# A change to a kernel

A Trainium2 kernel in raw Bass. Each change is traced through the code before it is run; then its result is given, and at the end why.

## The inputs

From the reference program:

~~~python
D_MODEL = 2048
BATCH = 1
SEQ = 256
DEPTH = 1
HEAD_DIM = 128
MIX_WIDTH = D_MODEL
N_HEADS_DIFF = MIX_WIDTH // (2 * HEAD_DIM)
N_HEADS_DIL = MIX_WIDTH // (2 * HEAD_DIM)
DIFF_QK_DIM = HEAD_DIM // 2
DIFF_WIDTH = N_HEADS_DIFF * HEAD_DIM
DIL_WIDTH = N_HEADS_DIL * HEAD_DIM
IN_COLS = 3 * DIFF_WIDTH + 3 * DIL_WIDTH
D_FF = 4 * D_MODEL
DILATION_CONFIGS = ((128, 1), (512, 4), (2048, 16))
BLOCK = 128
ROPE_THETA = 10000.0
LN_EPS = 1e-5
SUBLN_EPS = 1e-5
NEG = -1e30
DEEPNORM_ALPHA = (2.0 * DEPTH) ** 0.25
DEEPNORM_BETA = (8.0 * DEPTH) ** -0.25
kernel_name = "hymba_diffattn_dilated_sqrelu_deepnorm"
_drawn_inputs = setup_inputs
def setup_inputs(seed: int = 0) -> dict:
    key = jax.random.key(seed)
    ks = jax.random.split(key, 16)
    f32 = jnp.float32
    x = jax.random.normal(ks[0], (BATCH, SEQ, D_MODEL), f32)
    w_in = jax.random.normal(ks[1], (DEPTH, D_MODEL, IN_COLS), f32) * D_MODEL ** -0.5
    col_scale = jnp.concatenate([
        jnp.ones((2 * DIFF_WIDTH,), f32), jnp.full((DIFF_WIDTH,), DEEPNORM_BETA, f32),
        jnp.ones((2 * DIL_WIDTH,), f32), jnp.full((DIL_WIDTH,), DEEPNORM_BETA, f32)])
    w_in = w_in * col_scale
    lambda_q1 = 0.1 * jax.random.normal(ks[2], (DEPTH, DIFF_QK_DIM), f32)
    lambda_k1 = 0.1 * jax.random.normal(ks[3], (DEPTH, DIFF_QK_DIM), f32)
    lambda_q2 = 0.1 * jax.random.normal(ks[4], (DEPTH, DIFF_QK_DIM), f32)
    lambda_k2 = 0.1 * jax.random.normal(ks[5], (DEPTH, DIFF_QK_DIM), f32)
    subln_g = 1.0 + 0.02 * jax.random.normal(ks[6], (DEPTH, HEAD_DIM), f32)
    w_out = jax.random.normal(ks[7], (DEPTH, MIX_WIDTH, D_MODEL), f32) * (MIX_WIDTH ** -0.5 * DEEPNORM_BETA)
    ln1_g = 1.0 + 0.02 * jax.random.normal(ks[8], (DEPTH, D_MODEL), f32)
    ln1_b = 0.02 * jax.random.normal(ks[9], (DEPTH, D_MODEL), f32)
    w_ff1 = jax.random.normal(ks[10], (DEPTH, D_MODEL, D_FF), f32) * (D_MODEL ** -0.5 * DEEPNORM_BETA)
    w_ff2 = jax.random.normal(ks[11], (DEPTH, D_FF, D_MODEL), f32) * (D_FF ** -0.5 * DEEPNORM_BETA)
    ln2_g = 1.0 + 0.02 * jax.random.normal(ks[12], (DEPTH, D_MODEL), f32)
    ln2_b = 0.02 * jax.random.normal(ks[13], (DEPTH, D_MODEL), f32)
    return {"x": x, "w_in": w_in, "lambda_q1": lambda_q1, "lambda_k1": lambda_k1,
            "lambda_q2": lambda_q2, "lambda_k2": lambda_k2, "subln_g": subln_g,
            "w_out": w_out, "ln1_g": ln1_g, "ln1_b": ln1_b, "w_ff1": w_ff1,
            "w_ff2": w_ff2, "ln2_g": ln2_g, "ln2_b": ln2_b}
def setup_inputs(seed=0):
    import zlib
    import numpy as np
    out = dict(_drawn_inputs(seed))
    spreads = {}
    factors = {'lambda_k2': 6.302,
     'subln_g': 22.287,
     'ln1_g': 7.801,
     'ln1_b': 7.542,
     'ln2_g': 8.483,
     'ln2_b': 8.076}
    for name, (base, spread) in spreads.items():
        noise = np.random.default_rng([zlib.crc32(name.encode()), seed]).standard_normal(out[name].shape)
        drawn = base * np.exp(spread * noise) if base else spread * noise
        out[name] = __import__('jax').numpy.asarray(drawn.astype(out[name].dtype))
    for name, factor in factors.items():
        out[name] = (out[name] * factor).astype(out[name].dtype)
    return out
~~~

## The kernel

This version passes the check below. Parts that the changes do not touch are left out, as marked.

~~~python
import concourse.bass as bass
import numpy as np
from concourse import mybir
P = 128
F32 = mybir.dt.float32
F32R = mybir.dt.float32r
ALU = mybir.AluOpType
ACT = mybir.ActivationFunctionType
AX = mybir.AxisListType
SEQ, D_MODEL, D_FF, HEAD_DIM = 256, 2048, 8192, 128
TT = SEQ // P
HEADS = D_MODEL // HEAD_DIM
N_DIFF = HEADS // 2
HALF_DIM = HEAD_DIM // 2
KT = D_MODEL // P
KT_FF = D_FF // P
NC = 512
CHUNKS = D_MODEL // NC
CHUNKS_FF = D_FF // NC
KU = 2
SLOTS = 4
UPH = KT // KU
GROUPS = 4
PER_GROUP = HEADS // GROUPS
IN_CHUNKS = 3 * GROUPS
U_OUT = UPH * IN_CHUNKS
U_FF1 = U_OUT + UPH * CHUNKS
TPC = NC // P
WARM_UP = 10
SPARE = 2
BY_TOK = SLOTS + SPARE
PIECES = [(tt, c) for tt in range(TT) for c in range(CHUNKS)]
OUT_ORDER = ([(n, k) for n in range(2) for k in range(UPH - 2)]
             + [(n, k) for k in (UPH - 2, UPH - 1) for n in range(2)]
# ... lines 35 to 44 stand in the diff
for group in range(GROUPS):
    pairs = [(which, group, half) for half in range(2) for which in range(2)]
    IN_PLAN += [(2, group, 0)] + pairs if group == 0 else pairs + [(2, group, 0)]
IN_UNITS = [(c, k) for c, (which, group, half) in enumerate(IN_PLAN)
            for k in range(UPH if which == 2 else KT // KQ)]
CHUNK_END = [max(u for u, (c, k) in enumerate(IN_UNITS) if c == i) for i in range(len(IN_PLAN))]
ROPE_CHUNK = [i for i, (which, group, half) in enumerate(IN_PLAN) if which < 2]
VALUE_CHUNK = [i for i, (which, group, half) in enumerate(IN_PLAN) if which == 2]
ROPE_AFTER = [CHUNK_END[i] for i in ROPE_CHUNK]
VALUES_AFTER = [CHUNK_END[i] for i in VALUE_CHUNK]
FF_PARTS = ((0, 7), (7, 16))
FAST_CHUNKS = range(1, CHUNKS_FF - 1)
MIXED = CHUNKS_FF - 2
BLOCKS = [12 if c == MIXED else 11 if c in FAST_CHUNKS else 8 for c in range(CHUNKS_FF)]
HID_AT = [2 * sum(BLOCKS[FF_PARTS[c >= FF_PARTS[0][1]][0]:c]) for c in range(CHUNKS_FF)]
HALF = D_MODEL // 2
FF1_PART = UPH * FF_PARTS[0][1]
def pass_order(part, half):
    tiles = [t for c in range(*FF_PARTS[part]) for t in (TPC * c, TPC * c + 2)]
    fast = [t for t in tiles if t % TPC == 2 and t // TPC in FAST_CHUNKS]
    opens_plain = (part, half) == (1, 0)
    if opens_plain:
        fast.remove(TPC * MIXED + 2)
    plain = [t for t in tiles if t not in fast]
    order = plain[:2] if opens_plain else []
    for t, u in zip(fast, plain[len(order):]):
        order += [(t, True), u]
    order += [t for t in plain if t not in order]
    return [t if isinstance(t, tuple) else (t, False) for t in order]
PASSES = [(part, half) for part in range(2) for half in range(2)]
PAIRS = [(p, t) for p, (part, half) in enumerate(PASSES) for t, fast in pass_order(part, half)]
FAST = [fast for part, half in PASSES for t, fast in pass_order(part, half)]
PASS_START = [min(q for q, (of, t) in enumerate(PAIRS) if of == p) for p in range(len(PASSES))]
PASS_END = [max(q for q, (of, t) in enumerate(PAIRS) if of == p) + 1 for p in range(len(PASSES))]
NTH = [FAST[:q].count(FAST[q]) for q in range(len(PAIRS))]
FAST_END = [FAST[:end].count(True) for end in PASS_END]
# ... lines 81 to 90 left out
LAMBDA_INIT = 0.8 - 0.6
# ... lines 92 to 106 left out
    for at, dim in ((T_ROPE_A, HALF_DIM), (T_ROPE_B, HEAD_DIM)):
# ... lines 108 to 118 left out
    for at, added in ((T_MASK_A, np.where(causal, 0.0, NEG)),
                      (T_MASK_B, np.where(count > 0, np.log(np.maximum(count, 1)), NEG))):
# ... lines 121 to 124 left out
    return slice(0, P) if tt == 0 else slice(P, KEYS)
def hybrid_layer(nc, x, x_turned, w_in, lq1, lk1, lq2, lk2, subln_g, w_out, ln1_g, ln1_b, w_ff1, w_ff2,
                 ln2_g, ln2_b, table, out):
    base = -(-nc.sbuf_base // 64) * 64
    KB = 1024
    def at(name, shape, dtype, offset):
        return nc.alloc_sbuf_tensor_at(name, shape, dtype, offset=base + offset)
    w_raw = at("w_raw", [P, SLOTS, KU * NC], F32, 0)
    w_hi = at("w_hi", [P, SLOTS, KU * NC], F32R, 16 * KB)
    w_lo = at("w_lo", [P, SLOTS, KU * NC], F32R, 32 * KB)
    relu = at("relu", [P, TT, NC], F32, 48 * KB)
    hidden = at("hidden", [P, 12, P], F32, 48 * KB)
    mid = at("mid", [P, 2, NC], F32, 48 * KB)
    small = at("small", [P, 128], F32, 54 * KB)
    ident_t = at("ident_t", [P, P], F32, 54 * KB + 512)
    X0 = 55 * KB
    x1T = at("x1T", [P, KT, 2, SEQ], F32R, X0)
    x1T_hi, x1T_lo = x1T[:, :, 0, :], x1T[:, :, 1, :]
    H0 = X0 + 32 * KB
    hid = at("hid", [P, 97 * KB // 4], F32R, H0)
    zeros = at("zeros", [P, P], F32, H0)
    ln2_gb = at("ln2_gb", [P, 2, D_MODEL], F32, H0)
    mixT_hi = at("mixT_hi", [P, HEADS, SEQ], F32R, H0)
    mixT_lo = at("mixT_lo", [P, HEADS, SEQ], F32R, H0 + 16 * KB)
    xT = at("xT", [P, KT, 2, SEQ], F32R, H0 + 32 * KB)
    xT_hi, xT_lo = xT[:, :, 0, :], xT[:, :, 1, :]
    ln1_gb = at("ln1_gb", [P, 2, D_MODEL], F32, H0 + 64 * KB)
    side_hi = at("side_hi", [P, SLOTS, KU * NC], F32R, H0 + 32 * KB)
    side_lo = at("side_lo", [P, SLOTS, KU * NC], F32R, H0 + 48 * KB)
    side_raw = at("side_raw", [P, SLOTS, KU * NC], F32, H0 + 80 * KB)
    A0 = H0 + 80 * KB
    tables = at("tables", [P, T_COLS - P], F32, A0)
    qk_sum = at("qk_sum", [P, 2, SEQ], F32, A0 + 8 * KB)
    qk_rot = at("qk_rot", [P, 2, SEQ], F32, A0 + 10 * KB)
    qk_cos = at("qk_cos", [P, 2, SEQ], F32, A0 + 12 * KB)
# ... lines 160 to 166 stand in the diff
    E0 = H0 + 121 * KB
    sum_raw = at("sum_raw", [P, 4 * NC], F32, E0)
    sum_lo = at("sum_lo", [P, 4 * NC], F32R, E0)
    sum_hi = at("sum_hi", [P, 4 * NC], F32R, H0 + 97 * KB)
    last_hi = at("last_hi", [P, 4 * NC], F32R, X0 + 20 * KB)
    last_lo = at("last_lo", [P, 4 * NC], F32R, H0 + 16 * KB)
    last_raw = at("last_raw", [P, 4 * NC], F32, H0 + 24 * KB)
    own_hi = [at("own_hi0", [P, 3 * NC], F32R, H0 + 74 * KB), at("own_hi1", [P, 3 * NC], F32R, X0)]
    own_lo = [at("own_lo0", [P, 3 * NC], F32R, H0 + 80 * KB),
              at("own_lo1", [P, 3 * NC], F32R, X0 + 6 * KB)]
    more_raw = [at("more_raw0", [P, 4 * NC], F32, H0 + 89 * KB),
                at("more_raw1", [P, 4 * NC], F32, X0 + 12 * KB)]
    final_probs = at("final_probs", [P, KEYS], F32, 48 * KB)
    probsT = at("probsT", [P, KEYS], F32, 48 * KB + 1536)
    o_sb = at("o_sb", [P, TT, P], F32, 48 * KB + 3072)
    squares = at("squares", [P, TT, P], F32, A0 + 22 * KB)
# ... lines 183 to 189 stand in the diff
    subln_scaled, neg_lam, lam_sum, lam_exp = part(25, 1), part(26, 1), part(28, 2), part(30, 2)
    mean_var, inv_std, var_eps = part(32, 4), part(36, 2), part(38, 2)
    eps_sum = part(42, 2)
    stats = part(48, TT * CHUNKS * 6)
    lam_in = at("lam_in", [P, 4, HALF_DIM], F32, A0 + 23 * KB)
    lam_prod = at("lam_prod", [P, 2, HALF_DIM], F32, H0 + 64 * KB)
    spare_out_hi = at("spare_out_hi", [P, SPARE, KU * NC], F32R, X0 + 16 * KB)
    spare_lo = at("spare_lo", [P, SPARE, KU * NC], F32R, X0 + 24 * KB)
    def bank(name, first, count):
        return nc.alloc_psum_tensor(name, [P, count, NC], F32)
    low_ps, high_ps = bank("low_ps", 0, 2 * TT), bank("high_ps", 4, 2 * TT)
    proj_ps = [low_ps[:, 0:TT, :], low_ps[:, TT:2 * TT, :]]
    acc_ps = proj_ps[0]
    scores_ps = high_ps[:, 0:2, :]
    turn_ps, out_ps = high_ps[:, 2:3, :], high_ps[:, 3:4, :]
    piece_ps = [scores_ps[:, 0, :], scores_ps[:, 1, :], turn_ps[:, 0, :], out_ps[:, 0, :]]
    sems = {}
    def sem(name):
        sems[name] = nc.alloc_semaphore(name)
        return sems[name]
    w_loaded = [sem(f"w_loaded{s}") for s in range(SLOTS)]
    side_loaded = [sem(f"side_loaded{s}") for s in range(SLOTS)]
    side_rounded, side_split = sem("side_rounded"), sem("side_split")
    half_loaded = [sem(f"half_loaded{k}") for k in range(SLOTS)]
    half_rounded, half_split = sem("half_rounded"), sem("half_split")
    w_rounded, w_split, w_used = sem("w_rounded"), sem("w_split"), sem("w_used")
    ident_loaded, tables_loaded = sem("ident_loaded"), sem("tables_loaded")
    x_loaded = [sem(f"x_loaded{k}") for k in range(UPH)]
    lam_loaded, gb1_loaded, gb2_loaded = sem("lam_loaded"), sem("gb1_loaded"), sem("gb2_loaded")
    lam_mult, lam_summed, lam_exped, lam_ready = (
        sem("lam_mult"), sem("lam_summed"), sem("lam_exped"), sem("lam_ready"))
    powers_ready, zeroed = sem("powers_ready"), sem("zeroed")
    y1_loaded, x_rounded, x_split = sem("y1_loaded"), sem("x_rounded"), sem("x_split")
    turned, turn_rounded, turn_split = sem("turned"), sem("turn_rounded"), sem("turn_split")
    proj_done, v_copied = sem("proj_done"), sem("v_copied")
# ... lines 225 to 230 left out
    pv_done, squared = sem("pv_done"), sem("squared")
    mean_ready, root_ready, scale_ready = sem("mean_ready"), sem("root_ready"), sem("scale_ready")
    o_ready, o_turned = sem("o_ready"), sem("o_turned")
    mix_rounded, mix_split = sem("mix_rounded"), sem("mix_split")
# ... lines 235 to 278 left out
    def maps_of(h):
        return 2 if h < N_DIFF else 1
    def in_chunk(i):
        g, part = i // 3, i % 3
        return 6 * (g // 2) + 2 * part + g % 2
# ... lines 284 to 298 left out
    def sync_program(sp):
# ... lines 300 to 308 left out
        for u in range(UPH, U_OUT):
            load_in_unit(sp, u)
            if u in X_AT:
                cols = slice(X_AT.index(u) * KU * P, (X_AT.index(u) + 1) * KU * P)
# ... lines 313 to 347 left out
        for i, (tt, cols) in enumerate(LAST_PIECES):
# ... lines 349 to 360 left out
    def load_pair(sp, q):
        p, t = PAIRS[q]
        part, half = PASSES[p]
        if q == 0:
            sp.wait_ge(w_used, U_FF1 + UPH)
        elif q == LAST:
            sp.wait_ge(fast_used, 3 * (FAST_END[2] + LAST_AFTER))
            sp.wait_ge(plain_used, PLAIN_END[2] + LAST_AFTER)
        elif q in (1, 2, PART_END, PART_END + 1):
            sp.wait_ge(w_split, U_FF1 + UPH * FF_PARTS[part][1] - (2 if q in (1, PART_END) else 0))
        elif q == PART_END + 2:
            sp.wait_ge(plain_split, 2 * PLAIN_END[1])
        elif q == PART_END + 5:
            sp.wait_ge(w_used, U_FF1 + UPH * CHUNKS_FF)
        elif FAST[q - 3]:
# ... lines 376 to 381 left out
    def tensor_program(pe):
        def warm_up(count):
            for _ in range(count):
                pe.matmul(proj_ps[1][:, 0, 0:P], zeros[:, :], zeros[:, :], start=True, stop=True)
# ... lines 386 to 409 left out
        def products(u, k, left_hi, left_lo, acc, cols, kts, free=None, tok_done=None, tts=(0, 1),
# ... lines 411 to 415 left out
            for tt in tts:
                if free is not None and k == 0:
                    free(tt)
                slot = u % SLOTS if isinstance(u, int) else k % SLOTS
                ins = half_products(k, home or (w_hi, w_lo, slot), left_hi, left_lo, acc, cols,
                                    kts, tt)
                if tt == TT - 1:
                    ins.then_inc(w_used, 1)
                elif tok_done is not None and KU * (k + 1) == kts:
                    ins.then_inc(tok_done, 1)
        def tok_by_tok(unit, first, count, inside=None):
            for tt in range(TT):
                for k in range(first, first + count):
                    unit(k, tts=(tt,))
                    if inside and (tt, k) in inside:
                        inside[tt, k]()
        def score(h):
            if h == 0:
                pe.wait_ge(ident_loaded, 16)
            g, j = h // PER_GROUP, h % PER_GROUP
            pe.wait_ge(roped, 4 * g + 2 * (j // 2) + 2)
            width = P // maps_of(h)
            for m in range(maps_of(h)):
                rows = slice(m * width, (m + 1) * width)
                for tt in range(TT):
                    ins = pe.matmul(scores_ps[:, m, keys_of(tt)],
                                    qT[rows, g % 2, j, tt * P:(tt + 1) * P],
                                    kT[rows, g % 2, j, 0:(tt + 1) * P], start=True, stop=True)
            ins.then_inc(scores_done, 1)
        def turn_probs(h):
            pe.wait_ge(combined, h + 1)
            if h:
                pe.wait_ge(probsT_copied, h)
            for b in range(3):
                ins = pe.transpose(turn_ps[:, 0, b * P:(b + 1) * P],
                                   final_probs[:, b * P:(b + 1) * P], ident_t[:, :])
            ins.then_inc(probs_turned, 1)
        def weigh_values(h):
            j, maps = h % PER_GROUP, maps_of(h)
            pe.wait_ge(probsT_copied, h + 1)
            pe.wait_ge(v_copied, h // PER_GROUP + 1)
            if h:
                pe.wait_ge(mix_split, h)
# ... lines 459 to 465 stand in the diff
            ins.then_inc(pv_done, 1)
        def turn_output(h):
            pe.wait_ge(o_ready, h + 1)
            for tt in range(TT):
                ins = pe.transpose(out_ps[:, 0, SEQ + tt * P:SEQ + (tt + 1) * P], o_sb[:, tt, :],
                                   ident_t[:, :])
            ins.then_inc(o_turned, 1)
        def between_units(u):
            if u in OUTPUT_AT:
                turn_output(OUTPUT_AT.index(u))
            if u in VALUES_AT:
                weigh_values(VALUES_AT.index(u))
            if u in PROBS_AT:
                turn_probs(PROBS_AT.index(u))
            if u in SCORE_AT:
                score(SCORE_AT.index(u))
        def qk_products(u, k, banks):
            pe.wait_ge(w_split, u + 1)
            slot = u % SLOTS
            for b in range(2):
                for kk in range(KQ):
                    t = KQ * k + kk
                    cols = slice(kk * 2 * P + b * P, kk * 2 * P + (b + 1) * P)
                    def of_hi():
                        return pe.matmul(banks[:, b, :], w_hi[:, slot, cols],
                                         xT[:, t, :, :].rearrange("p h t -> p (h t)"),
                                         start=(t == 0), stop=(t == KT - 1))
                    def of_lo():
                        return pe.matmul(banks[:, b, 0:SEQ], w_lo[:, slot, cols], xT[:, t, 0, :],
                                         start=False, stop=False)
                    if t == 0:
                        of_hi()
                        of_lo()
                    else:
                        of_lo()
                        ins = of_hi()
            ins.then_inc(w_used, 1)
        def first_unit(k):
            for kk in range(KU):
                t, cols = KU * k + kk, slice(kk * NC, (kk + 1) * NC)
                pe.wait_ge(x_rounded, k + 1)
                pe.wait_ge((half_rounded, w_rounded)[kk], k + 1)
                for tt in range(TT):
                    pe.matmul(proj_ps[0][:, tt, :], xT_hi[:, t, tt * P:(tt + 1) * P],
                              w_hi[:, k, cols], start=(t == 0), stop=False)
                pe.wait_ge(x_split, k + 1)
                for tt in range(TT):
                    pe.matmul(proj_ps[0][:, tt, :], xT_lo[:, t, tt * P:(tt + 1) * P],
                              w_hi[:, k, cols], start=False, stop=False)
                pe.wait_ge((half_split, w_split)[kk], k + 1)
                for tt in range(TT):
                    ins = pe.matmul(proj_ps[0][:, tt, :], xT_hi[:, t, tt * P:(tt + 1) * P],
                                    w_lo[:, k, cols], start=False, stop=False)
            ins.then_inc(w_used, 1)
        def in_unit(u):
            c, k = IN_UNITS[u]
            if k == 0 and c >= 2:
                if c - 2 in VALUE_CHUNK:
                    pe.wait_ge(v_copied, VALUE_CHUNK.index(c - 2) + 1)
                else:
                    pe.wait_ge(qk_summed, ROPE_CHUNK.index(c - 2) + 1)
# ... lines 527 to 531 left out
            if IN_PLAN[c][0] == 2:
                products(u, k, lambda t: xT_hi[:, t, :], lambda t: xT_lo[:, t, :], proj_ps[c % 2], NC,
                         KT)
            else:
                qk_products(u, k, proj_ps[c % 2])
# ... lines 537 to 541 left out
        def out_unit(i, tts=(0, 1)):
            n, k = OUT_ORDER[i]
            def free(tt):
                if n == 0:
                    pe.wait_ge(qk_summed, 4 * GROUPS)
                elif n == 1:
                    pe.wait_ge(v_copied, GROUPS)
                else:
                    pe.wait_ge(y1_summed, TT * (n - 2) + tt + 1)
            if n < 2:
                pe.wait_ge(mix_split, KU * (k + 1))
            spare = i >= UPH * CHUNKS - SPARE
            products(U_OUT + i, k, lambda t: mixT_hi[:, t, :], lambda t: mixT_lo[:, t, :],
                     proj_ps[n % 2], NC, KT, free, out_done, tts,
# ... lines 556 to 559 left out
        after = {(1, UPH - 4): 0, (1, UPH - 2): 1}
        tok_by_tok(lambda k, tts: out_unit(UPH * (CHUNKS - 1) + k, tts), UPH - BY_TOK, BY_TOK,
                   {when: lambda i=i: transpose_piece(i) for when, i in after.items()})
        def first_ff1_unit(k, tts=(0, 1)):
            def free(tt):
                pe.wait_ge(y1_summed, TT * (CHUNKS - 2) + tt + 1)
            for tt in tts:
                pe.wait_ge(turn_split, PIECES.index((tt, KU * k // TPC)) + 1)
# ... lines 568 to 577 left out
        def hidden_unit(i, k, banks):
            if k == 0 and i > 1:
                if i == 2:
                    pe.wait_ge(hid_split, 1)
                elif i == FF_PARTS[1][0]:
                    pe.wait_ge(low_drained, 2)
                elif i == FF_PARTS[1][0] + 1:
# ... lines 585 to 624 left out
        def fast_group(q):
            p, t = PAIRS[q]
            part, half = PASSES[p]
# ... lines 628 to 633 left out
            def of_own(n):
                cols = slice(n * NC, (n + 1) * NC)
                return own_hi[part][:, cols], own_lo[part][:, cols]
# ... lines 637 to 682 left out
        after = {(0, 0): 2, (0, 2): 3, (0, 5): 4, (1, 0): 5, (1, 1): 6, (1, 3): 7}
# ... lines 684 to 696 left out
            pair_group(q)
        def tail_products(q, tt, half):
            pe.wait_ge(plain_split, 2 * (NTH[q] + 1))
            for n in range(2):
                ins = plain_products(q, n, tt, half, False, q == len(PAIRS) - 1 and n == 1)
            return ins
        blocks = [(tt, half) for tt in range(TT) for half in range(2)]
        tail = range(len(PAIRS) - TAIL, len(PAIRS))
        for tt, half in blocks[:2]:
            for q in tail[:-1]:
                tail_products(q, tt, half)
        for tt, half in blocks[:2]:
            tail_products(tail[-1], tt, half).then_inc(tail_done, 1)
        for tt, half in blocks[2:]:
            for q in tail:
                ins = tail_products(q, tt, half)
            ins.then_inc(tail_done, 1)
    def scalar_program(act):
        def round_unit(u, slot, lap, back=SLOTS, units=1):
            act.wait_ge(w_loaded[slot], 16 * lap)
            if u >= SLOTS:
                act.wait_ge(w_used, u - (back - 1))
            act.activation(w_hi[:, slot, :], w_raw[:, slot, :], ACT.Copy).then_inc(w_rounded, units)
        def round_spare(n, slot, lap, hi):
            act.wait_ge(w_loaded[slot], 16 * lap)
            act.activation(hi[:, n, :], w_raw[:, slot, :], ACT.Copy).then_inc(w_rounded, 1)
        def step(n):
            round_unit(n + SLOTS, n % SLOTS, n // SLOTS + 2)
        def ahead_mlp(first, k, back=SLOTS, units=1):
            round_unit(first + (k + SLOTS), k % SLOTS, first // SLOTS + (k // SLOTS + 1),
                       back=back, units=units)
        def round_x(i):
            act.wait_ge(x_loaded[i], 16)
            act.activation(xT_hi[:, i * KU:(i + 1) * KU, :], x_raw[:, i * KU:(i + 1) * KU, :],
                           ACT.Copy).then_inc(x_rounded, 1)
# ... lines 732 to 738 stand in the diff
            if r:
                act.wait_ge(roped, r)
            act.activation(qk_sum[:, :, :], proj_ps[i % 2][:, :, SEQ:2 * SEQ], ACT.Copy).then_inc(
                low_copied, 1)
        def rotate(r):
            act.wait_ge(qk_summed, r + 1)
            half = P // maps_of(PER_GROUP * (r // 4)) // 2
            for first in range(0, P, 2 * half):
                for a, b in ((first, first + half), (first + half, first)):
                    ins = act.activation(qk_rot[a:a + half, :, :], qk_sum[b:b + half, :, :], ACT.Copy)
            ins.then_inc(rotated, 1)
        def exponentials(h):
            act.wait_ge(max_found, 2 * h + 2)
            for tt in range(TT):
                for m in range(maps_of(h)):
                    i = 2 * tt + m
                    ins = act.activation(probs[:, m, keys_of(tt)], scores[:, m, keys_of(tt)], ACT.Exp,
                                         bias=neg_max[:, i:i + 1], accum_out=row_sum[:, i:i + 1])
            ins.then_inc(exp_done, 1)
        def copy_probsT(h):
            act.wait_ge(probs_turned, h + 1)
            act.activation(probsT[:, :], turn_ps[:, 0, 0:KEYS], ACT.Copy).then_inc(probsT_copied, 1)
        def square_sums(h):
            act.wait_ge(pv_done, h + 1)
# ... lines 763 to 769 stand in the diff
            act.wait_ge(scale_ready, h + 1)
            for tt in range(TT):
                ins = act.activation(o_sb[:, tt, :], out_ps[:, 0, tt * P:(tt + 1) * P], ACT.Copy,
                                     scale=o_scale[:, tt:tt + 1])
            ins.then_inc(o_ready, 1)
        def round_mix(h):
            if h < N_DIFF:
                act.wait_ge(o_turned, h + 1)
            else:
                act.wait_ge(pv_done, h + 1)
            act.activation(mixT_hi[:, h, :], out_ps[:, 0, SEQ:2 * SEQ], ACT.Copy,
                           scale=subln_scaled if h < N_DIFF else 1.0).then_inc(mix_rounded, 1)
        def attention_before(n):
            if n - 1 in SCORE_AT:
                exponentials(SCORE_AT.index(n - 1))
        def attention_after(n):
            if n in ROPE_AFTER:
                copy_low(ROPE_AFTER.index(n))
            if n - 1 in ROPE_AFTER:
# ... lines 789 to 796 stand in the diff
                h = VALUES_AT.index(n)
                if h < N_DIFF:
# ... lines 799 to 804 stand in the diff
            round_x(k)
            for kk, (loaded, rounded) in enumerate(((half_loaded[k], half_rounded),
                                                    (w_loaded[k], w_rounded))):
                cols = slice(kk * NC, (kk + 1) * NC)
                act.wait_ge(loaded, 16)
                act.activation(w_hi[:, k, cols], w_raw[:, k, cols], ACT.Copy).then_inc(rounded, 1)
        for k in range(SLOTS):
            round_x(SLOTS + k)
            step(k)
        for n in range(SLOTS, U_OUT + UPH * (CHUNKS - 1)):
            if n == UPH + 2:
                act.wait_ge(lam_loaded, 16 * 5)
                act.activation(subln_scaled, subln, ACT.Copy,
                               scale=(1.0 - LAMBDA_INIT) * HEAD_DIM ** 0.5)
                act.wait_ge(lam_summed, 2)
                act.activation(lam_exp, lam_sum, ACT.Exp).then_inc(lam_exped, 1)
            attention_before(n)
            step(n)
            attention_after(n)
        def round_piece(i):
            tt, c = PIECES[i]
            act.wait_ge(turned, i + 1)
            act.activation(x1T_hi[:, c * TPC:(c + 1) * TPC, tt * P:(tt + 1) * P],
                           piece_ps[i % 4].rearrange("p (k t) -> p k t", k=TPC),
                           ACT.Copy).then_inc(turn_rounded, 1)
        last_out = U_OUT + UPH * (CHUNKS - 1)
        def round_side(k):
            act.wait_ge(side_loaded[k], 16)
            act.activation(side_hi[:, k, :], side_raw[:, k, :], ACT.Copy).then_inc(side_rounded, 1)
        step(last_out)
        round_side(0)
        step(last_out + 1)
        for n in range(SPARE):
            round_spare(n, n + SLOTS - SPARE, U_FF1 // SLOTS, spare_out_hi)
        for k in range(1, SLOTS):
            round_side(k)
# ... lines 841 to 851 left out
        def round_first_hidden():
            act.wait_ge(hid_turned, 1)
            act.activation(hid_part(0, False), scores_ps.rearrange("p b n -> p (b n)"),
                           ACT.Copy).then_inc(hid_rounded, 1)
        def copy_low_part(i):
            act.wait_ge(w_used, UPH * i + (U_FF1 + UPH))
            act.wait_ge(hid_split, i)
            act.activation(hidden[:, 0:2 * TPC, :].rearrange("p (k h) t -> p k (h t)", h=TT),
                           banks_of(i)[:, :, SEQ:2 * SEQ], ACT.Copy).then_inc(hid_copied, 1)
        def round_hidden(i):
            act.wait_ge(hid_squared, i + 1)
            act.activation(hid_part(i, False), hidden[:, 0:BLOCKS[i], :].rearrange("p b t -> p (b t)"),
                           ACT.Copy).then_inc(hid_rounded, 1)
        def round_late(n):
# ... lines 866 to 871 left out
            act.activation(w_hi[:, n % SLOTS, :], w_raw[:, slot, :], ACT.Copy).then_inc(w_rounded, 1)
        def round_plain(q):
            n = NTH[q]
            part = PASSES[PAIRS[q][0]][0]
# ... lines 876 to 878 left out
            elif n in (0, 1, PLAIN_END[1], PLAIN_END[1] + 1):
                act.wait_ge(w_used, U_FF1 + UPH * FF_PARTS[part][1] - (2 if n in (0, PLAIN_END[1]) else 0))
            else:
                act.wait_ge(plain_used, n - 1)
            for b in range(2):
                cols = slice(b * HALF, (b + 1) * HALF)
                act.activation(plain_home(n)[0][:, cols], pair_raw(q)[:, cols], ACT.Copy).then_inc(
                    plain_rounded, 1)
        def round_sums(q):
            g = NTH[q]
            act.wait_ge(fast_summed, 3 * g + 1)
            act.activation(sum_hi[:, 0:2 * NC], sum_raw[:, 0:2 * NC], ACT.Copy).then_inc(fast_rounded, 1)
            act.wait_ge(fast_summed, 3 * g + 3)
            act.activation(sum_hi[:, 2 * NC:4 * NC], sum_raw[:, 2 * NC:4 * NC], ACT.Copy).then_inc(
                fast_rounded, 1)
        def round_own(q):
            g, part = NTH[q], PASSES[PAIRS[q][0]][0]
            act.wait_ge(pair_loaded[PAIR_SLOT[q]], 32 * PAIR_LAP[q])
            if part and g == FAST_END[1]:
                act.wait_ge(w_used, U_FF1 + UPH * CHUNKS_FF)
            elif g:
                act.wait_ge(fast_used, 3 * g)
            act.activation(own_hi[part][:, :], pair_raw(q)[:, NC:4 * NC], ACT.Copy).then_inc(
# ... lines 902 to 908 left out
        def copy_first(p):
# ... lines 910 to 912 left out
            act.activation(mid[:, 0, :], low_ps[:, 0, :], ACT.Copy).then_inc(first_copied, 1)
# ... lines 914 to 959 left out
    def vector_program(dve):
# ... lines 961 to 969 left out
            split_unit(first + (k + SLOTS), k % SLOTS, units)
        def split_x(i):
            dve.wait_ge(x_rounded, i + 1)
            hi, lo = (t[:, i * KU:(i + 1) * KU, :] for t in (xT_hi, xT_lo))
            dve.tensor_tensor(lo, x_raw[:, i * KU:(i + 1) * KU, :], hi.bitcast(F32),
                              ALU.subtract).then_inc(x_split, 1)
        def rope_table(r, n):
            t0 = (T_ROPE_A if r // 4 < GROUPS // 2 else T_ROPE_B) - P + n * SEQ
            return tables[:, t0:t0 + SEQ].unsqueeze(1).to_broadcast([P, 2, SEQ])
        def sum_qk(r):
            dve.wait_ge(low_copied, r + 1)
            dve.tensor_tensor(qk_sum[:, :, :], proj_ps[ROPE_CHUNK[r] % 2][:, :, 0:SEQ],
                              qk_sum[:, :, :], ALU.add).then_inc(qk_summed, 1)
            dve.wait_ge(qk_summed, r + 1)
            dve.tensor_tensor(qk_cos[:, :, :], qk_sum[:, :, :], rope_table(r, 0),
                              ALU.mult).then_inc(rope_terms, 1)
        def rope(r):
            dve.wait_ge(rotated, r + 1)
            dve.tensor_tensor(qk_rot[:, :, :], qk_rot[:, :, :], rope_table(r, 1),
                              ALU.mult).then_inc(rope_terms, 1)
            dve.wait_ge(rope_terms, 2 * r + 2)
            group, half = r // 4, r // 2 % 2
            dst = (qT, kT)[r % 2][:, group % 2, 2 * half:2 * half + 2, :]
            dve.tensor_tensor(dst, qk_cos[:, :, :], qk_rot[:, :, :], ALU.add).then_inc(roped, 1)
        def mask_and_max(h):
            maps = maps_of(h)
            t0 = (T_MASK_A if maps == 2 else T_MASK_B) - P
            mask = tables[:, t0:t0 + KEYS].unsqueeze(1).to_broadcast([P, maps, KEYS])
            scale = float((P // maps) ** -0.5)
            dve.wait_ge(scores_done, h + 1)
            dve.scalar_tensor_tensor(out=scores[:, 0:maps, :], in0=scores_ps[:, 0:maps, 0:KEYS],
                                     scalar=scale, in1=mask, op0=ALU.mult,
                                     op1=ALU.add).then_inc(masked, 1)
            dve.wait_ge(masked, h + 1)
            for tt in range(TT):
# ... lines 1005 to 1020 stand in the diff
                    ins = dve.tensor_scalar(final_probs[:, keys_of(tt)], probs[:, 0, keys_of(tt)],
                                            inv_sum[:, 2 * tt:2 * tt + 1], None, ALU.mult)
                ins.then_inc(combined, 1)
                return
            dve.scalar_tensor_tensor(out=diff_scale, in0=row_sum[:, 0:4:2], scalar=neg_lam,
                                     in1=inv_sum[:, 1:4:2], op0=ALU.mult,
                                     op1=ALU.mult).then_inc(diff_scaled, 1)
            dve.wait_ge(diff_scaled, h + 1)
            for tt in range(TT):
                ins = dve.scalar_tensor_tensor(
                    out=final_probs[:, keys_of(tt)], in0=probs[:, 1, keys_of(tt)],
                    scalar=diff_scale[:, tt:tt + 1], in1=probs[:, 0, keys_of(tt)],
                    op0=ALU.mult, op1=ALU.add)
            ins.then_inc(combined, 1)
        def split_mix(h):
            dve.wait_ge(mix_rounded, h + 1)
            src, hi, lo = out_ps[:, 0, SEQ:2 * SEQ], mixT_hi[:, h, :].bitcast(F32), mixT_lo[:, h, :]
            if h < N_DIFF:
                dve.scalar_tensor_tensor(out=lo, in0=src, scalar=subln_scaled, in1=hi, op0=ALU.mult,
                                         op1=ALU.subtract).then_inc(mix_split, 1)
            else:
                dve.tensor_tensor(lo, src, hi, ALU.subtract).then_inc(mix_split, 1)
        def attention_before(n):
            if n in SCORE_AT:
                mask_and_max(SCORE_AT.index(n))
            if n - 1 in SCORE_AT:
                invert_sums(SCORE_AT.index(n - 1))
                combine(SCORE_AT.index(n - 1))
        def attention_after(n):
            if n in ROPE_AFTER:
                sum_qk(ROPE_AFTER.index(n))
            if n - 1 in ROPE_AFTER:
                rope(ROPE_AFTER.index(n - 1))
            if n in OUTPUT_AT:
                split_mix(OUTPUT_AT.index(n))
            if n in VALUES_AT and VALUES_AT.index(n) >= N_DIFF:
                split_mix(VALUES_AT.index(n))
# ... lines 1058 to 1071 left out
        def lam_sums():
            dve.wait_ge(lam_loaded, 16 * 5)
            for n in range(2):
                dve.tensor_tensor(lam_prod[:, n, :], lam_in[:, 2 * n, :], lam_in[:, 2 * n + 1, :],
                                  ALU.mult).then_inc(lam_mult, 1)
# ... lines 1077 to 1097 left out
        def add_residual(n, y, acc, tok_done, end, summed, tts=(0, 1)):
            if y is y1:
                dve.wait_ge(y1_loaded, 16 * UPH)
            for tt in tts:
# ... lines 1102 to 1106 left out
                dve.scalar_tensor_tensor(out=y[:, tt, cols], in0=y[:, tt, cols], scalar=ALPHA,
                                         in1=acc[:, tt, :], op0=ALU.mult,
# ... lines 1109 to 1118 left out
        def centre(norm, tt, cols, y, gb):
            dve.wait_ge(moments, TT * norm + tt + 1)
            dve.scalar_tensor_tensor(out=y[:, tt, cols], in0=y[:, tt, cols],
                                     scalar=mean_var[:, 2 * tt:2 * tt + 1], in1=gb[:, 0, cols],
                                     op0=ALU.subtract, op1=ALU.mult).then_inc(centred, 1)
        def finish_norm(norm, count, tt, cols, y, gb, ready):
            dve.wait_ge(centred, count)
            dve.wait_ge(std_ready, TT * norm + tt + 1)
            dve.scalar_tensor_tensor(out=y[:, tt, cols], in0=y[:, tt, cols],
                                     scalar=inv_std[:, tt:tt + 1], in1=gb[:, 1, cols],
                                     op0=ALU.mult, op1=ALU.add).then_inc(ready, 1)
        for n in range(OUT_END[0] - 1, UPH * (CHUNKS - 1)):
            done = [c for c in range(CHUNKS - 1) if n == OUT_END[c] - 1]
            for c in done:
                add_residual(c, y1, proj_ps[c % 2], out_done, U_OUT + OUT_END[c], y1_summed)
# ... lines 1134 to 1137 left out
        def sums_done(tt):
            add_residual(CHUNKS - 1, y1, proj_ps[(CHUNKS - 1) % 2], out_done, U_FF1, y1_summed, (tt,))
# ... lines 1140 to 1187 left out
        def square_first():
            dve.wait_ge(relu_done, TT)
            dve.tensor_tensor(relu[:, :, :], relu[:, :, :], relu[:, :, :], ALU.mult).then_inc(
# ... lines 1191 to 1201 left out
        def square_hidden(i):
# ... lines 1203 to 1205 left out
            dve.scalar_tensor_tensor(out=whole, in0=whole, scalar=0.0, in1=whole, op0=ALU.max,
                                     op1=ALU.mult).then_inc(hid_powered if fast else hid_squared, 1)
            if not fast:
                return
            f = FAST_CHUNKS.index(i)
# ... lines 1211 to 1263 left out
        def split_own(q):
            g, part = NTH[q], PASSES[PAIRS[q][0]][0]
            dve.wait_ge(fast_rounded, 3 * g + 3)
            dve.tensor_tensor(own_lo[part][:, :], pair_raw(q)[:, NC:4 * NC],
                              own_hi[part][:, :].bitcast(F32), ALU.subtract).then_inc(fast_split, 1)
# ... lines 1269 to 1275 left out
        def drain_low(p):
            part, half = PASSES[p]
            front = slice(half * HALF, half * HALF + NC)
            back = slice(half * HALF + NC, (half + 1) * HALF)
            alpha = 1.0 if part else ALPHA
# ... lines 1281 to 1283 left out
            dve.scalar_tensor_tensor(out=y1[:, 0, back], in0=y1[:, 0, back], scalar=alpha,
                                     in1=low_ps[:, 0, :], op0=ALU.mult, op1=ALU.add)
# ... lines 1286 to 1289 left out
            dve.scalar_tensor_tensor(out=y1[:, 1, back], in0=y1[:, 1, back], scalar=alpha,
                                     in1=mid[:, 0, :], op0=ALU.mult, op1=ALU.subtract)
            dve.wait_ge(mid_made, 4 * p + 3)
            dve.scalar_tensor_tensor(out=y1[:, :, front], in0=y1[:, :, front], scalar=alpha,
                                     in1=mid[:, 1, :].unsqueeze(1).to_broadcast([P, TT, NC]),
                                     op0=ALU.mult, op1=ALU.add).then_inc(mid_made, 1)
# ... lines 1296 to 1351 left out
        for q in range(6, PART_END):
            if q == PASS_END[0] - 1:
                end_pass(0)
            elif q == PASS_END[1] - 1:
                drain_low(1)
                split_pair(q)
            elif q != PASS_START[1]:
# ... lines 1359 to 1383 left out
        for q in range(PART_END + 6, len(PAIRS)):
            if q == PASS_END[2] - 1:
                end_pass(2)
                dve.wait_ge(y2_summed, 3 * 3)
            elif q != PASS_START[3]:
                split_pair(q)
            if q - PASS_START[3] in (3, 5, 7, 9):
                n, tt = divmod((q - PASS_START[3] - 3) // 2, TT)
                final_stats(tt, n)
        drain_low(3)
        dve.wait_ge(low_drained, 4)
        dve.wait_ge(gb2_loaded, 32)
        count = len(PIECES)
        front, back = [[cols for t, cols in LAST_PIECES if t == tt] for tt in range(TT)]
        add_tail(0, 0, 1, 1, 1)
        final_stats(0, 2)
        add_tail(0, 1, 1, 2, 2)
        final_stats(0, 3)
        final_moments(0, 6)
        for cols in front:
            centre(1, 0, cols, y1, ln2_gb)
        add_tail(1, 0, 1, 3, 3)
        final_stats(1, 2)
        finish_norm(1, count + 1, 0, front[0], y1, ln2_gb, y2_ready)
        finish_norm(1, count + 2, 0, front[1], y1, ln2_gb, y2_ready)
        add_tail(1, 1, 1, 4, 4)
        final_stats(1, 3)
        final_moments(1, 8)
        finish_norm(1, count + 3, 0, front[2], y1, ln2_gb, y2_ready)
        centre(1, 1, back[0], y1, ln2_gb)
        for n, cols in enumerate(back):
            if n + 1 < len(back):
                centre(1, 1, back[n + 1], y1, ln2_gb)
            finish_norm(1, count + 4 + n, 1, cols, y1, ln2_gb, y2_ready)
    def gpsimd_program(pool):
        pool.wait_ge(powers_ready, 2)
        def rms_scale(h):
            pool.wait_ge(squared, h + 1)
            pool.tensor_tensor(mean_sq, sum_sq, eps_sum, ALU.add).then_inc(mean_ready, 1)
# ... lines 1423 to 1429 stand in the diff
                pool.wait_ge(moments, n)
                pool.tensor_scalar(var_eps[:, tt:tt + 1], mean_var[:, 2 * tt + 1:2 * tt + 2], EPS,
                                   None, ALU.add).then_inc(var_ready, 1)
                pool.wait_ge(var_ready, n)
                pool.tensor_tensor(inv_std[:, tt:tt + 1], var_eps[:, tt:tt + 1],
                                   minus_half[:, tt:tt + 1], ALU.pow).then_inc(std_ready, 1)
        pool.wait_ge(w_used, SLOTS + 1)
        pool.dma_start(ident_t[:, :], table[:, 0:P]).then_inc(ident_loaded, 16)
        for n, v in enumerate((lq1, lk1, lq2, lk2)):
            pool.dma_start(lam_in[:, n, :], v.partition_broadcast(P).rearrange(
                "p l d -> p (l d)")).then_inc(lam_loaded, 16)
        pool.dma_start(subln, subln_g.rearrange("l d -> d l")).then_inc(lam_loaded, 16)
        pool.dma_start(tables[:, :], table[:, P:T_COLS]).then_inc(tables_loaded, 16)
        for h in range(N_DIFF):
            rms_scale(h)
        for n, v in enumerate((ln1_g, ln1_b)):
            pool.wait_ge(lam_summed, 2)
            pool.dma_start(ln1_gb[:, n, :], v.partition_broadcast(P).rearrange(
                "p l d -> p (l d)")).then_inc(gb1_loaded, 16)
        norm_scale(0)
        norm_scale(1)
    with nc.Block() as block:
        @block.sync
        def _(sp):
            sync_program(sp)
        @block.tensor
        def _(pe):
            tensor_program(pe)
        @block.scalar
        def _(act):
            scalar_program(act)
        @block.vector
        def _(dve):
            vector_program(dve)
        @block.gpsimd
# ... lines 1465 to 1484 left out
~~~

## The check

Each version is built for the chip and then run in the instruction-level simulator with its race detector on. The run must end, and the outputs must be finite and agree with the reference within bounds. A version can fail by a data race, a semaphore race, a deadlock, NaN or inf, wrong values, a read of memory that it has not written, or a refusal by the build. The simulator fills memory that was never written with NaN and refuses most reads of bytes that still belong to an earlier tile. The race detector takes semaphore waits and drains, with what follows from them, as order. Queue order serves between TensorE's matmuls and transposes, except in the row-tile case below; on another engine it does not order a compute instruction's write after an earlier compute instruction's read, whatever the distance. It also counts as data races, when nothing orders them, two engines on one PSUM bank and 32-partition quadrant, reads included; two matmuls from different row tiles of one tiling mode into one bank and quadrant; and two Pool instructions in which different Q7 cores both read or both write the same 16 partitions, the cores being counted from each operand's start partition. A wait on an engine's compute instruction covers its earlier compute instructions. Most reads of SBUF or PSUM bytes last written under another tensor's name are refused, padding included.

## Change 1, to the kernel above

~~~diff
--- before.py
+++ after.py
@@ -35,10 +35,9 @@
              + [(n, k) for n in range(2, CHUNKS) for k in range(UPH)])
 OUT_END = [OUT_ORDER.index((n, UPH - 1)) + 1 for n in range(CHUNKS)]
 SCORE_AT = [24 * (h // 4) + 22 + (6 if h < HEADS - 4 else 3) * (h % 4) for h in range(HEADS)]
-STEP = [3 if h < HEADS - 4 else 2 for h in range(HEADS)]
-PROBS_AT = [SCORE_AT[h] + STEP[h] for h in range(HEADS)]
-VALUES_AT = [SCORE_AT[h] + 2 * STEP[h] for h in range(HEADS)]
-OUTPUT_AT = [SCORE_AT[h] + 3 * STEP[h] for h in range(N_DIFF)]
+PROBS_AT = SCORE_AT[1:] + [SCORE_AT[-1] + 2]
+VALUES_AT = SCORE_AT[2:] + [SCORE_AT[-1] + 2, SCORE_AT[-1] + 4]
+OUTPUT_AT = [VALUES_AT[h] + 3 for h in range(N_DIFF)]
 KQ = 4
 X_AT = [4 * UPH + 2 * k for k in range(UPH)]
 IN_PLAN = []
@@ -160,7 +159,7 @@
     scores = at("scores", [P, 2, KEYS], F32, A0 + 19 * KB)
     qT = at("qT", [P, 2, PER_GROUP, SEQ], F32, X0)
     kT = at("kT", [P, 2, PER_GROUP, SEQ], F32, X0 + 8 * KB)
-    v_sb = at("v_sb", [P, TT, NC], F32, X0 + 16 * KB)
+    v_sb = [at(f"v_sb{n}", [P, TT, NC], F32, X0 + 16 * KB + n * 8 * KB) for n in range(2)]
     probs = at("probs", [P, 2, KEYS], F32, X0 + 20 * KB)
     x_raw = at("x_raw", [P, KT, SEQ], F32, A0 + 25 * KB)
     y1 = at("y1", [P, TT, D_MODEL], F32, A0 + 25 * KB)
@@ -183,7 +182,7 @@
     def part(first, n):
         return small[:, first:first + n]
     neg_max, row_sum = part(0, 4), part(4, 4)
-    inv_sums = [part(8, 4), part(100, 4)]
+    inv_sums = [part(8, 4), part(100, 4), part(104, 4)]
     diff_scale, sum_sq, o_scale = part(12, 2), part(14, 2), part(16, 2)
     mean_sq, root = part(18, 2), part(20, 2)
     minus_half, subln = part(22, 2), part(24, 1)
@@ -459,7 +458,7 @@
             for tt, key_tile, block in ((0, 0, 0), (1, 0, 1), (1, 1, 2)):
                 first = (0 if maps == 2 else SEQ) + tt * P
                 weights = probsT[:, block * P:(block + 1) * P]
-                values = v_sb[:, key_tile, j * P:(j + 1) * P]
+                values = v_sb[h // PER_GROUP % 2][:, key_tile, j * P:(j + 1) * P]
                 left, right = (weights, values) if maps == 2 else (values, weights)
                 ins = pe.matmul(out_ps[:, 0, first:first + P], left, right,
                                 start=(key_tile == 0), stop=(key_tile == tt))
@@ -732,7 +731,7 @@
         def copy_v(g):
             i = VALUE_CHUNK[g]
             act.wait_ge(w_used, CHUNK_END[i] + 1)
-            act.activation(v_sb[:, :, :], proj_ps[i % 2][:, :, :], ACT.Copy).then_inc(v_copied, 1)
+            act.activation(v_sb[g % 2][:, :, :], proj_ps[i % 2][:, :, :], ACT.Copy).then_inc(v_copied, 1)
         def copy_low(r):
             i = ROPE_CHUNK[r]
             act.wait_ge(w_used, CHUNK_END[i] + 1)
@@ -763,7 +762,7 @@
             act.wait_ge(sum_inverted, h + 1)
             for tt in range(TT):
                 ins = act.activation(squares[:, tt, :], out_ps[:, 0, tt * P:(tt + 1) * P], ACT.Square,
-                                     scale=inv_sums[h % 2][:, 2 * tt:2 * tt + 1],
+                                     scale=inv_sums[h % 3][:, 2 * tt:2 * tt + 1],
                                      accum_out=sum_sq[:, tt:tt + 1])
             ins.then_inc(squared, 1)
         def scale_output(h):
@@ -789,8 +788,6 @@
                 rotate(ROPE_AFTER.index(n - 1))
             if n in VALUES_AFTER:
                 copy_v(VALUES_AFTER.index(n))
-            if n in PROBS_AT:
-                copy_probsT(PROBS_AT.index(n))
             if n in OUTPUT_AT:
                 round_mix(OUTPUT_AT.index(n))
             if n in VALUES_AT:
@@ -799,6 +796,8 @@
                     square_sums(h)
                 else:
                     round_mix(h)
+            if n in PROBS_AT:
+                copy_probsT(PROBS_AT.index(n))
             if n - 1 in VALUES_AT and VALUES_AT.index(n - 1) < N_DIFF:
                 scale_output(VALUES_AT.index(n - 1))
         for k in range(SLOTS):
@@ -1005,16 +1004,16 @@
                 dve.tensor_reduce(neg_max[:, 2 * tt:2 * tt + maps], scores[:, 0:maps, keys_of(tt)],
                                   AX.X, ALU.max, negate=True).then_inc(max_found, 1)
         def invert_sums(h):
-            inv_sum = inv_sums[h % 2]
+            inv_sum = inv_sums[h % 3]
             dve.wait_ge(exp_done, h + 1)
-            if h >= 2:
-                dve.wait_ge(scale_ready, min(h - 1, N_DIFF))
+            if h >= 3:
+                dve.wait_ge(scale_ready, min(h - 2, N_DIFF))
             if maps_of(h) == 2:
                 dve.reciprocal(inv_sum[:, :], row_sum[:, :]).then_inc(sum_inverted, 1)
             else:
                 dve.reciprocal(inv_sum[:, 0:4:2], row_sum[:, 0:4:2]).then_inc(sum_inverted, 1)
         def combine(h):
-            inv_sum = inv_sums[h % 2]
+            inv_sum = inv_sums[h % 3]
             dve.wait_ge(sum_inverted, h + 1)
             if maps_of(h) == 1:
                 for tt in range(TT):
@@ -1423,7 +1422,7 @@
             pool.wait_ge(mean_ready, h + 1)
             pool.tensor_tensor(root, mean_sq, minus_half, ALU.pow).then_inc(root_ready, 1)
             pool.wait_ge(root_ready, h + 1)
-            pool.tensor_tensor(o_scale, root, inv_sums[h % 2][:, 0:4:2], ALU.mult).then_inc(scale_ready, 1)
+            pool.tensor_tensor(o_scale, root, inv_sums[h % 3][:, 0:4:2], ALU.mult).then_inc(scale_ready, 1)
         def norm_scale(norm):
             for tt in range(TT):
                 n = TT * norm + tt + 1
~~~

### Trace

1. The diff, hunk by hunk.
- Schedule: `STEP` goes; `PROBS_AT[h]` becomes `SCORE_AT[h+1]`, `VALUES_AT[h]` becomes `SCORE_AT[h+2]`, `OUTPUT_AT[h] = VALUES_AT[h] + 3`.
- `v_sb` becomes two tensors `[P, 2, 512]` fp32, at X0+16 KB and X0+24 KB.
- `inv_sums` gains `part(104, 4)`.
- `weigh_values` reads `v_sb[h // 4 % 2]`.
- `copy_v` writes `v_sb[g % 2]`.
- `square_sums` reads `inv_sums[h % 3]`.
- ScalarE's `copy_probsT` moves behind `round_mix` and `square_sums`.
- `invert_sums` and `combine` use `h % 3`; the wait becomes `scale_ready >= min(h - 2, 8)` for h >= 3.
- Pool's `rms_scale` reads `inv_sums[h % 3]`.

2. The schedule in numbers.
SCORE_AT = 22, 28, 34, 40, 46, ..., 82, 88, 94, 97, 100, 103.
PROBS_AT = 28, 34, ..., 88, 94 (h=11), 97, 100, 103, 105.
VALUES_AT = 34, 40, ..., 76 (h=7), 82, 88, 94 (h=10), 97, 100, 103 (h=13), 105, 107.
OUTPUT_AT = 37, 43, ..., 79.
Value chunks end at units 7, 47, 71, 95: group 0 is 8 value units then 16 q/k units, and later groups put the values last. No list holds a repeated entry, so `.index` is unambiguous. On TensorE, unit 34 runs `weigh_values(0)`, `turn_probs(1)`, `score(2)`.

3. Space. Each `v_sb` is 2 × 512 × 4 = 4096 bytes. `v_sb0` covers X0+16 to 20 KB, as before. `probs` starts at X0+20 KB and takes 2 × 384 × 4 = 3072 bytes. `v_sb1` covers X0+24 to 28 KB, clear of both. `part(104, 4)` lies inside 128 columns and beyond `stats` (48 to 95) and `part(100, 4)`. Operand types and engines are unchanged.

4. Does `v_sb1` collide with `spare_lo` (X0+24 to 32 KB) or `x1T`? Its last reader is `weigh_values(15)` at unit 107. The spare slots belong to out units 30 and 31, after `round_spare` near unit 121, whose preceding `step` waits on `w_used` far beyond 107. The writer of `spare_lo` is left out. `copy_v(1)` writes `v_sb1` whole under its name, and `pe.wait_ge(v_copied, h // PER_GROUP + 1)` orders the read.

5. Is a value buffer overwritten while in use? `copy_v(2)` at 71 writes `v_sb0`; its last reader is `weigh_values(3)` at 52. `copy_v(3)` at 95 writes `v_sb1`; its last reader is `weigh_values(7)` at 76. `act.wait_ge(w_used, CHUNK_END[i] + 1)` waits on a TensorE instruction issued after those readers, which covers them. Heads 8 to 11 read `v_sb0` up to unit 97, untouched by `copy_v(3)`.

6. `inv_sums`. `invert_sums(3)` at unit 41 overwrites buffer 0 and waits `scale_ready >= 1`, raised by `rms_scale(0)`, which waited `squared >= 1` from `square_sums(0)` at 34. Both of these readers are covered. For h=10 the wait is 8, covering head 7 in buffer 1. `square_sums(h)` runs at SCORE_AT[h+2] and `invert_sums(h+3)` a score later, so no cycle forms.

7. `probsT`. `copy_probsT(1)` at 34 overwrites what `weigh_values(0)` reads at 34. It waits `probs_turned >= 2`, raised by `turn_probs(1)`, which TensorE issues after `weigh_values(0)`; the wait covers the earlier matmuls. At 105, `weigh_values(14)` precedes `turn_probs(15)` likewise. `turn_ps` is guarded by `pe.wait_ge(probsT_copied, h)`.

8. `out_ps`. `weigh_values(1)` at 40 waits `mix_split >= 1`, from `split_mix(0)` at 37, after `round_mix(0)`, after `turn_output(0)`, after `scale_output(0)` at 35. At 82, `weigh_values(8)` waits `mix_split >= 8`, raised at 79. The tail 94, 97, 100, 103, 105, 107 has each split in the unit of its own values. The bank passes from engine to engine by waits.

9. `final_probs`. `combine(h+1)` overwrites it at SCORE_AT[h+1]+1 and `turn_probs(h)` reads it at SCORE_AT[h+1]. Is the read ordered first? TensorE issues `turn_probs(0)` before `score(1)` at 28. The chain `scores_done >= 2`, `masked`, `max_found`, `exp_done`, `sum_inverted` then leads to `combine(1)`, so the write follows the read.

10. `scores_ps`, `scores`, `probs`, `row_sum`. `score(h)` has no wait for `mask_and_max(h-1)`. `turn_probs(h-1)` stands just ahead of it and waits `combined >= h`, which covers that read and `exponentials(h-1)`. From `score(h)` the order passes to `mask_and_max(h)` and `exponentials(h)`, so their writes follow `combine(h-1)`.

11. The single buffers: `sum_sq` and `o_scale`, shared with Pool, and `squares` and `o_sb`. `square_sums(1)` waits `pv_done >= 2`, after `mix_split >= 1`, after `o_turned`, `o_ready` and `scale_ready >= 1`. That chain covers `rms_scale(0)`, `scale_output(0)` and `turn_output(0)`.

12. `qT` and `kT`. SCORE_AT is unchanged. `rope(8)` writes `qT[:, 0]` after chunk end 51; the last reader is `score(3)` at 40, covered through `w_used`, `low_copied` and `rotated`.

13. Deadlock inside a unit. At 34 ScalarE runs `step(34)`, `square_sums(0)`, `copy_probsT(1)`. These need `pv_done >= 1` and `probs_turned >= 2`, which TensorE raises in that order; the first needs `probsT_copied >= 1` from unit 28. `turn_probs(1)` needs `combined >= 2` from VectorE at 29. `exponentials(2)` at 35 needs `max_found`, after `score(2)`. At 94, `split_mix(10)` follows `mask_and_max(12)` on VectorE, and nothing TensorE issues at 94 needs `mix_split >= 11`. No cycle shows.

14. The out projection. U_OUT is 96 and `out_unit` waits `mix_split >= 2(k + 1)` for n < 2. OUT_ORDER: i=0 to 5 are (0, 0..5), i=6 to 11 are (1, 0..5), then (0,6), (1,6), (0,7), (1,7). Unit 96+k needs 2k+2 splits: 2, 4, 6, 8, 10, 12 at units 96 to 101. The splits stand at 11 after unit 94 and 12 after unit 97, so unit 101 is served. Unit 107 again needs 12. Unit 108 needs 14, raised at 103; unit 110 needs 16, raised at 107. The last values step was 107 before the change as well (103 + 4), so the loops' reach is enough. The TensorE and VectorE loops calling `between_units` and `attention_after` are left out.

15. Later tenants of attention memory. `side_raw` at H0+80 KB and `y1` loads have waits in lines left out. The final steps of head 15 (103, 105, 107) keep their positions; earlier heads only move later within that bound. `x_raw`/`y1` is untouched by attention. The `ln1_gb` DMA now issues after `rms_scale(7)` at about 76, long before its use.

16. Weighing. No printed line shows a race, a cycle, an overlap in a live range or a wrong index. The riskiest new access is `combine(h+1)` overwriting `final_probs` one unit after `turn_probs(h)` reads it; `dve.wait_ge(scores_done, h + 1)` closes it, since `score(h+1)` is issued after the transposes. Next is `v_sb1` under `spare_lo`, whose writer is unseen. The forecast is a pass.

Verdict before the run: it passes the check (chance of passing: 85 in 100).

### Result

The version passed the check. It also gave the right result on a Trainium2 chip.

## Why change 1 passed

A near version failed with a data race:

~~~text
PsumBankConflict: PSUM bank conflict (core 0): Activation READ(high_ps) and the earlier PE WRITE(high_ps) both use PSUM bank 7, partitions 0-31, and nothing orders them: the earlier instruction is PE instruction #656 and engine Activation is only synchronized with PE instructions through #653.
Prior Instruction I-1604 :  PE Matmult out=[dt.float32@high_ps_set+1664:[[2048, 128], [1, 128]]] in=[dt.float32@v_sb0_75_set+640:[[1024, 128], [1, 128]], dt.float32@probsT_93_set+256:[[384, 128], [1, 128]]] start_tensor_calc=False stop_tensor_calc=True tile_size=(128, 128) tile_position=(0, 0)  update:S[pv_done]++1
[cut]
~~~

From that version to this one:

~~~diff
--- before.py
+++ after.py
@@ -38,5 +38,5 @@
 PROBS_AT = SCORE_AT[1:] + [SCORE_AT[-1] + 2]
 VALUES_AT = SCORE_AT[2:] + [SCORE_AT[-1] + 2, SCORE_AT[-1] + 4]
-OUTPUT_AT = SCORE_AT[3:N_DIFF + 2] + [VALUES_AT[N_DIFF - 1] + 3]
+OUTPUT_AT = [VALUES_AT[h] + 3 for h in range(N_DIFF)]
 KQ = 4
 X_AT = [4 * UPH + 2 * k for k in range(UPH)]
@@ -454,7 +454,5 @@
             pe.wait_ge(probsT_copied, h + 1)
             pe.wait_ge(v_copied, h // PER_GROUP + 1)
-            if maps == 2 and h:
-                pe.wait_ge(o_ready, h)
-            elif h:
+            if h:
                 pe.wait_ge(mix_split, h)
             for tt, key_tile, block in ((0, 0, 0), (1, 0, 1), (1, 1, 2)):
@@ -468,6 +466,4 @@
         def turn_output(h):
             pe.wait_ge(o_ready, h + 1)
-            if h:
-                pe.wait_ge(mix_split, h)
             for tt in range(TT):
                 ins = pe.transpose(out_ps[:, 0, SEQ + tt * P:SEQ + (tt + 1) * P], o_sb[:, tt, :],
~~~

The tightest place is `out_ps`, one PSUM bank that TensorE writes (`weigh_values`, `turn_output`) and that ScalarE (`square_sums`, `scale_output`, `round_mix`) and VectorE (`split_mix`) read. The rule is the check's, and the Trainium skill's "PSUM — Partial Sum Buffer" agrees: two engines in one bank and quadrant collide even on disjoint columns.

`OUTPUT_AT = [VALUES_AT[h] + 3 ...]` puts head 0's output at unit 37, between `weigh_values(0)` at 34 and `weigh_values(1)` at 40. `pe.wait_ge(mix_split, h)` then holds head 1's matmuls until `split_mix(0)`, which follows `round_mix(0)`, has left the bank.

The near version set `OUTPUT_AT[0] = SCORE_AT[3] = 40`, and for this bank `weigh_values(1)` waited only on `o_ready`. At unit 40 TensorE issued the two transposes of `turn_output(0)` and then the three matmuls of `weigh_values(1)`. The message fits: I-1604 raises `pv_done`, writes bank 7 at +1664 = 1536 + 128 (`tt = 1`), and reads `v_sb0` at +640 = 512 + 128 (key tile 1, `j = 1`). ScalarE is synchronized through #653, three instructions before #656; #653 is then the last transpose. The reader is likely `round_mix(0)`, which waits only on `o_turned` and reads columns `SEQ:2 * SEQ`, disjoint from the matmul's. The separate chip run of the passing version gave the right result.

The trace in hindsight. Step 8 decided it: the chain from `scale_output(0)` at 35 through 37 to `mix_split >= 1` at 40 is the order the near version lacked; steps 9 and 10 closed `final_probs` and `scores_ps`. Step 5's "Heads 8 to 11 read `v_sb0` up to unit 97" holds on recount: `VALUES_AT[10] = 94`, `VALUES_AT[11] = SCORE_AT[13] = 97`, and group 2 uses `v_sb[0]`. Steps 4, 14 and 15 rested on left-out lines (the writer of `spare_lo`, the loops calling `between_units` and `attention_after`, the `side_raw` and `y1` loads); the pass settles those doubts for the simulator's check.

To carry over. When a schedule change moves the steps of consecutive heads that share one PSUM bank, list what TensorE issues in each unit. Check that every write into the bank waits on the previous head's last ScalarE or VectorE read, even where the columns differ.
